# A change to a kernel

A Trainium2 kernel in raw Bass. Each change is traced through the code before it is run; then its result is given, and at the end why.

## The inputs

From the reference program:

~~~python
D_MODEL = 1024
BATCH = 1
SEQ = 512
DEPTH = 1
GRID_W = 64
CTX_LEN = 256
HEAD_DIM = 64
ATTN_HEADS = 8
ATTN_KV_HEADS = 2
GQA_GROUP = ATTN_HEADS // ATTN_KV_HEADS
RET_HEADS = 8
ATTN_WIDTH = ATTN_HEADS * HEAD_DIM
KV_WIDTH = ATTN_KV_HEADS * HEAD_DIM
RET_WIDTH = RET_HEADS * HEAD_DIM
MIX_WIDTH = ATTN_WIDTH + RET_WIDTH
IN_PROJ_WIDTH = ATTN_WIDTH + 2 * KV_WIDTH + 4 * RET_WIDTH
SPLITS = (ATTN_WIDTH, ATTN_WIDTH + KV_WIDTH, ATTN_WIDTH + 2 * KV_WIDTH,
          ATTN_WIDTH + 2 * KV_WIDTH + RET_WIDTH, ATTN_WIDTH + 2 * KV_WIDTH + 2 * RET_WIDTH,
          ATTN_WIDTH + 2 * KV_WIDTH + 3 * RET_WIDTH)
FFN_HIDDEN = -(-8 * D_MODEL // (3 * 256)) * 256
N_MOD = 6
QBLOCK = 128
RET_CHUNK = 128
ROPE_BASE = 10000.0
ATTN_SCALE = HEAD_DIM ** -0.5
EPS = 1e-6
N_MIXERS = 2
N_HY_LAYERS = (DEPTH + N_MIXERS - 1) // N_MIXERS
N_ML_LAYERS = DEPTH // N_MIXERS
SHORT_W = 3
HY_EMB_BANDS = 16
HY_EMB_DIM = 1 + 2 * HY_EMB_BANDS
HY_FILTER_WIDTH = 64
ML_HEADS = 4
def setup_inputs(seed=0):
    out = dict(first_inputs(seed))
    for name, value in second_inputs(seed + 1).items():
        if name != "x":
            out[name + "_2"] = value
    return out
def setup_inputs(seed=0):
    import zlib
    import numpy as np
    out = dict(_drawn_inputs(seed))
    spreads = {}
    factors = {'g_post_mix': 3.685,
     'g_pre_ffn': 2.929,
     'g_post_ffn': 3.753,
     'q_norm_g': 8.0,
     'k_norm_g': 8.0,
     'mod_b_2': 3.708,
     'norm_g_2': 8.0,
     'final_g_2': 19.845,
     'hy_b_in_2': 8.0,
     'hy_sc_b_2': 8.0,
     'hy_f_b1_2': 8.0,
     'hy_f_b2_2': 8.0,
     'hy_f_b3_2': 7.363,
     'hy_freq_2': 8.0,
     'hy_b_out_2': 200.0,
     'ffn_conv_b_2': 58.98}
    for name, (base, spread) in spreads.items():
        noise = np.random.default_rng([zlib.crc32(name.encode()), seed]).standard_normal(out[name].shape)
        drawn = base * np.exp(spread * noise) if base else spread * noise
        out[name] = jnp.asarray(drawn.astype(out[name].dtype))
    for name, factor in factors.items():
        out[name] = (out[name] * factor).astype(out[name].dtype)
    return out
~~~

## The kernel

This version passes the check below. Parts that the changes do not touch are left out, as marked.

~~~python
from contextlib import ExitStack
import numpy as np
import concourse.bass as bass
from concourse import mybir
F32 = mybir.dt.float32
F32R = mybir.dt.float32r
ALU = mybir.AluOpType
ACT = mybir.ActivationFunctionType
P = 128
D = 1024
KT = D // P
L = 512
LC = 256
LA = L + LC
HD = 64
# ... lines 16 to 21 left out
MODU = NCHUNK * KT
GRID_W = 64
ROWS = L // GRID_W
HYF = 64
BANDS = 16
# ... lines 27 to 33 left out
COLS = [("g_pre_mix", KT), ("g_post_mix", KT), ("g_pre_ffn", KT), ("g_post_ffn", KT),
# ... lines 35 to 39 left out
COL = {}
NCOL = 0
for _name, _w in COLS:
    COL[_name] = NCOL
# ... lines 44 to 47 left out
DER = {}
NDER = 0
for _name, _w in DERS:
    DER[_name] = NDER
    NDER += _w
U1 = KT * P
U2 = FFN // 2
FH = FT // 2
# ... lines 56 to 62 stand in the diff
START, ORD, NUNIT, WIDTH = {}, {}, {}, {}
_g, _o = 0, {True: 0, False: 0}
for _name, _n, _w, _s in PHASES:
# ... lines 66 to 70 left out
class Own:
    def __init__(self, eng, sem):
        self.eng, self.sem, self.n, self.i, self.per = eng, sem, 0, None, 0
    def __call__(self, ins):
        ins.then_inc(self.sem, 1)
        self.n += 1
        self.eng.wait_ge(self.sem, self.n if self.i is None else self.base + self.i * self.per + (self.n - self.base))
    def enter(self, i, per):
        self.base, self.i, self.per = self.n, i, per
    def repeat(self, i):
        self.n, self.i = self.base, i
    def leave(self, times):
# ... lines 83 to 89 stand in the diff
        BASE = (nc.sbuf_base + 63) // 64 * 64
        K = 1024
        COLB = 4096
        colt = sb("colt", 0, [P, NCOL])
        o_der = (NCOL * 4 + 63) // 64 * 64
        dert = sb("dert", o_der, [P, NDER])
        assert o_der + NDER * 4 <= COLB
        feat = sb("feat", COLB, [HYF, L])
        o_mat = COLB + 2 * K
        ones = sb("ones", o_mat, [P, P])
        bones = sb("bones", o_mat + 512, [P, P])
        swap = sb("swap", o_mat + 1024, [P, P])
        ident = sb("ident", o_mat + 1536, [P, P])
        o_x = o_mat + 2 * K
        X = sb("X", o_x, [P, KT, L])
        o_raw = o_x + 16 * K
        wraw = sb("wraw", o_raw, [P, RAW, U2])
# ... lines 107 to 109 left out
        o_h = o_t + 20 * K
        H = sb("H", o_h, [P, 2, KT, L], F32R)
        Y = sb("Y", o_h, [P, KT, L])
        o_r = o_h + 32 * K
        assert BASE + o_r + 102 * K <= nc.sbuf_usable_end, (BASE + o_r + 102 * K, nc.sbuf_usable_end)
        sqb = sb("sqb", o_t, [P, 2, L])
        rstd = sb("rstd", o_t + 4 * K, [P, L])
        rstdc = sb("rstdc", o_t + 16 * K, [P, LC])
        accc = sb("accc", o_t + 17 * K, [P, LC])
# ... lines 119 to 129 stand in the diff
        rd = sb("rd", o_r + 16 * K + LA // P * VW * 4, [P, 4, P])
        Dg = sb("Dg", o_r + 16 * K + LA // P * VW * 4, [P, 4, P])
# ... lines 132 to 134 left out
        KR = sb("KR", o_r + 38 * K, [P, NPAIR, LA])
# ... lines 136 to 140 left out
        SQ = sb("SQ", o_r + 75 * K, [P, LA])
# ... lines 142 to 150 left out
        crow_t = sb("crow_t", o_r + 88 * K, [P, 2, D])
        assert 2 * D * 4 <= 8 * K
        qd = sb("qd", o_r + 92 * K, [P, 2, NPAIR, P])
        sink = sb("sink", o_r + 100 * K, [P, D], mybir.dt.bfloat16)
        KD = [[sb("KD00", o_t, [P, 512]), sb("KD01", o_t + 2 * K, [P, 512])],
              [sb("KD10", o_t + 4 * K, [P, 512]), sb("KD11", o_t + 16 * K, [P, 512])]]
        QFB = sb("QFB", o_t, [P, 2, 2, L])
        pr = sb("pr", o_t + 8 * K, [P, 2, L])
        Dm = sb("Dm", o_t + 12 * K, [P, 8, P])
# ... lines 160 to 167 stand in the diff
        sl = sb("sl", o_t, [P, 2, L])
        hv = sb("hv", o_t + 4 * K, [P, 2, L])
# ... lines 170 to 172 left out
        dect = sb("dect", o_h + 16 * K, [P, 2, 4, 512])
# ... lines 174 to 196 left out
        PS = stack.enter_context(nc.psum_tensor("PS", [P, 8, 512], F32))
        def col(name, i=0, n=1):
            return colt[:, COL[name] + i:COL[name] + i + n]
        def der(name, i=0, n=1):
            return dert[:, DER[name] + i:DER[name] + i + n]
        def sem(name):
            return stack.enter_context(nc.semaphore(name))
        s_small = sem("s_small")
        s_feat = sem("s_feat")
        s_x = sem("s_x")
        s_xc = sem("s_xc")
        s_rope = sem("s_rope")
        s_rd = sem("s_rd")
        s_crow = sem("s_crow")
# ... lines 211 to 214 left out
        s_out = sem("s_out")
        wload = [sem(f"wload{i}") for i in range(RAW)]
# ... lines 217 to 224 stand in the diff
        crow_on = sem("crow_on")
        s_act = sem("s_act")
        s_dve = sem("s_dve")
        s_pool = sem("s_pool")
        silu_c = sem("silu_c")
        f_mm, f_arg, f_sin = sem("f_mm"), sem("f_arg"), sem("f_sin")
        n_sq, n_acc, n_ss, n_rt = sem("n_sq"), sem("n_acc"), sem("n_ss"), sem("n_rt")
# ... lines 232 to 235 left out
        m_cols = sem("m_cols")
# ... lines 237 to 290 left out
        def shifted(tap):
            dy, dx = tap // 3 - 1, tap % 3 - 1
# ... lines 293 to 299 stand in the diff
        def totals(k):
            return len([j for j in range(k + 1) if j not in PE_SUMS])
        NH = {0: 0, 1: KT, 3: 2 * KT, 5: 3 * KT, 6: 4 * KT}
        NX = {2: 0, 4: KT}
        def last_tile(eng, k):
            eng.wait_ge(n_x if k in NX else n_h, (NX[k] if k in NX else NH[k]) + KT)
        def root_of(k):
            return rstdc[:, :] if k == 1 else rstd[:, :]
# ... lines 308 to 314 stand in the diff
                eng.wait_ge(n_x if k in NX else n_h, (NX[k] if k in NX else NH[k]) + kt + 1)
        KEY_ORDER = (4, 5, 0, 3, 1, 2)
        KEY_DECAY = (((0, 1), (1, 2)), ((0, 0), (1, 3)), ((0, 0),), ((1, 2),), ((0, 0), (1, 2)), ((0, 0), (1, 2)))
        KEY_BANK = ((3, 6), (3, 6), (7, None), (None, 3), (6, 7), (3, 6))
# ... lines 319 to 331 left out
        MOD_LEAD = 4
# ... lines 333 to 341 stand in the diff
                sp.dma_start(wraw[:, dst_slot, 0:WIDTH[name]], src).then_inc(wload[dst_slot], 16)
            def load_static(name, i):
                g = START[name] + i
                if g >= RAW:
# ... lines 346 to 360 stand in the diff
                    for u in range(RAW):
# ... lines 362 to 380 stand in the diff
                    sp.dma_start(ropet[:, :, :], rope).then_inc(s_rope, 16)
# ... lines 382 to 388 stand in the diff
            sp.dma_start(crow_t[:, 1, :], crow[:, 1]).then_inc(s_crow, 16)
            for i in range(8):
                load_static("w_out", i)
            def load_mod(k):
                sp.wait_ge(m_rd, MOD_B + k - MRING + 1)
                sp.dma_start(mring[k % MRING][:, :], mod_c[k]).then_inc(mload[k % MRING], 16)
            for x in range(2 * FT + 16):
                if x < 2 * FT:
                    load_static("ffn_in", x)
                else:
                    load_static("ffn_out", x - 2 * FT)
                    if x == 2 * FT + 7:
                        sp.wait_ge(w_done, ORD["ffn_out"])
                        sp.dma_start(dect[:, 0, :, :], decay[0]).then_inc(s_dec[0], 16)
                    elif x == 2 * FT + 9:
                        sp.wait_ge(m_rd, MOD_B + MOD_C)
                        sp.dma_start(fwo[0:HYF, :, :], fwout[0]).then_inc(s_hyc, 16)
                        sp.dma_start(fwo[HYF:P, :, :], fwout[1]).then_inc(s_hyc, 16)
# ... lines 407 to 429 left out
        def split_hi(act, name, i, r=None):
            o, g, n = ORD[name] + i, START[name] + i, WIDTH[name]
            k = 0 if r is None else r
            act.wait_ge(wload[g % RAW], k * 16 + 16 * (g // RAW + 1))
            if o >= 2:
                act.wait_ge(w_done, k * RAW + (o - 1))
            nc.scalar.activation(wsp[:, o % 2, 0, 0:n], wraw[:, g % RAW, 0:n], ACT.Copy).then_inc(w_hi, 1)
        def split_lo(dve, name, i, r=None):
            o, g, n = ORD[name] + i, START[name] + i, WIDTH[name]
            k = 0 if r is None else r
            dve.wait_ge(w_hi, k * RAW + (o + 1))
            nc.vector.tensor_tensor(wsp[:, o % 2, 1, 0:n], wraw[:, g % RAW, 0:n],
                                    wsp[:, o % 2, 0, 0:n].bitcast(F32), ALU.subtract).then_inc(w_lo, 1)
        def split_matmuls(pe, o, psum, h, kts, wk0, first, last, ready=None):
            mm = None
            for kt in kts:
# ... lines 446 to 448 left out
                for a, b in ((0, 0), (0, 1), (1, 0)):
                    mm = nc.tensor.matmul(psum, wsp[:, o % 2, a, wk * P:(wk + 1) * P], h[:, b, kt, :],
# ... lines 451 to 488 stand in the diff
                if j == 0:
                    pe.wait_ge(k_w, 1)
                elif j >= 2:
                    pe.wait_ge(k_hp, j - 1 if j <= 4 else j)
                for d in range(2):
                    if t == 0:
                        mm = nc.tensor.matmul(PS[:, b + d, :], fz[:, d, :], fwo[:, d, c * 512:(c + 1) * 512],
                                              start=True, stop=True)
                    else:
                        mm = nc.tensor.matmul(PS[:, b + d, :], feat[:, mt * 256 + par:(mt + 1) * 256:2],
# ... lines 499 to 528 stand in the diff
                    if n == 0:
                        pe.wait_ge(m_cols, 1)
# ... lines 531 to 540 left out
                elif roped(n):
# ... lines 542 to 547 left out
                    if normed_head(n):
                        if n > NV:
                            pe.wait_ge(q_rt, n - NQA + 1)
                        mm = nc.tensor.matmul(PS[:, 5, :], bones[:, :], SQ[:, 0:L], start=True, stop=True)
                        if n == NV:
                            mm = nc.tensor.matmul(PS[:, 6, 0:LC], bones[:, :], SQ[:, L:LA], start=True, stop=True)
# ... lines 554 to 565 left out
            def key_states(i):
# ... lines 567 to 573 left out
                for d, _ in KEY_DECAY[i]:
                    for t in range(NPAIR):
                        mm = nc.tensor.matmul(PS[:, KEY_BANK[i][d], t * P:(t + 1) * P], KD[i % 2][d][:, t * P:(t + 1) * P],
# ... lines 577 to 579 left out
                mm.then_inc(g_st, 1)
# ... lines 581 to 583 left out
            for n in range(22):
                pe.wait_ge(w_lo, ORD["w_in"] + n + 1)
                if n >= 2:
                    pe.wait_ge(q_ev, n - 1)
                if n != 1:
                    mm = latent_part(n)
                if n == 0:
                    pe.wait_ge(w_lo, ORD["w_in"] + 2)
                    latent_part(1)
                if n < NCTX:
                    mm = split_matmuls(pe, ORD["w_in"] + n, PS[:, 2 + n % 2, 0:LC], Hc, range(KT), 0, True, True,
                                       (n_h, KT) if n == 0 else None)
# ... lines 596 to 601 stand in the diff
                    key_states(n - 12)
            aux(21)
            def inner(h):
# ... lines 605 to 613 left out
                for c in range(4):
                    mm = nc.tensor.matmul(PS[:, 4 + h % 2, c * P:(c + 1) * P], KR[lo:lo + HD, t, c * P:(c + 1) * P],
                                          QR[lo:lo + HD, t, c * P:(c + 1) * P], start=True, stop=True)
                mm.then_inc(r_s, 1)
# ... lines 618 to 876 left out
        def _(act):
            own = Own(act, s_act)
            SC = nc.scalar
            def root(k):
                SC.preload_act_table_set("natural_log_exp_and_others")
                if k in PE_SUMS:
                    act.wait_ge(n_acc, acc_base(k + 1))
                else:
                    act.wait_ge(n_ss, totals(k))
                if k >= 2:
                    last_tile(act, k - 1)
                SC.activation(rtmp[:, :], PS[:, 6, :], ACT.Ln, bias=col("eps")).then_inc(n_rt, 1)
                act.wait_ge(n_rt, k + 1)
                SC.activation(rstd[:, :], rtmp[:, :], ACT.Exp, scale=-0.5).then_inc(n_rs, 1)
            def square(q, src, n=L):
                if q >= 2:
                    act.wait_ge(n_acc, acc_base(q // KT) + q % KT - 1)
                SC.activation(sqb[:, q % 2, 0:n], src, ACT.Square).then_inc(n_sq, 1)
# ... lines 895 to 897 left out
            def mod_col(chunk, kt, which=0):
                a = DER["mod"] + 2 * (KT * chunk + kt) + which
# ... lines 900 to 915 stand in the diff
            act.wait_ge(s_xc, 16)
# ... lines 917 to 925 stand in the diff
            SC.activation(rstd[:, :], rtmp[:, :], ACT.Exp, scale=-0.5).then_inc(n_rs, 1)
            SC.activation(rstdc[:, :], accc[:, :], ACT.Exp, scale=-0.5).then_inc(n_rs, 1)
            act.wait_ge(m_arg, 1)
            SC.activation(der("kd", 0, 32), der("kd", 0, 32), ACT.Exp).then_inc(r_kd, 1)
            SC.activation(der("gam", 0, 8), der("lg_p", 0, 8), ACT.Exp, scale=float(P)).then_inc(r_kd, 1)
            split_hi(act, "w_in", 0)
            split_hi(act, "w_in", 1)
            for kt in range(KT):
# ... lines 934 to 939 stand in the diff
                act.wait_ge(q_ss, 1 if m == NV else m - NQA + 2)
                if m == NV:
                    own(SC.activation(RT[:, L:LA], PS[:, 6, 0:LC], ACT.Ln, bias=col("eps")))
                else:
                    act.wait_ge(q_done, rope_count(m))
                own(SC.activation(RT[:, 0:L], PS[:, 5, :], ACT.Ln, bias=col("eps")))
                w_ = LA if m == NV else L
                SC.activation(RT[:, 0:w_], RT[:, 0:w_], ACT.Exp, scale=-0.5).then_inc(q_rt, 1)
            for n in range(22):
                act.wait_ge(w_done, ORD["w_in"] + n + 1)
                if n + 2 < 22:
                    split_hi(act, "w_in", n + 2)
                lat, ctx = PS[:, n % 2, :], PS[:, 2 + n % 2, 0:LC]
# ... lines 953 to 955 left out
                if n < NV:
                    if n >= 2:
# ... lines 958 to 963 stand in the diff
                if roped(n) and n - NV >= 2:
                    act.wait_ge(q_done, rope_count(n) - 1)
                if normed_head(n):
                    g = col("k_g") if n == NV else col("q_g")
# ... lines 968 to 972 left out
                elif n < NG:
                    own(SC.activation(KR[:, n - 6, L:LA], ctx, ACT.Copy, scale=HD**-0.5))
                    SC.activation(RU[:, n % 2, 0:L], lat, ACT.Copy, scale=HD**-0.5).then_inc(q_ev, 1)
                elif n < NQA:
# ... lines 977 to 985 stand in the diff
                elif n in (16, 17):
                    act.wait_ge(s_rd, 16)
                    for t in range(NPAIR):
                        d = n - 16
                        ins = SC.activation(qd[:, d, t, :], rd[:, 2 + d, :], ACT.Exp, scale=der("lg_p", 4 * d + t))
# ... lines 991 to 1100 left out
            for kt in range(KT):
                act.wait_ge(n_x, kt + 1)
                square(3 * KT + kt, X[:, kt, :])
            root(3)
# ... lines 1105 to 1111 stand in the diff
                    act.wait_ge(w_done, i * 4 + (ORD["ffn_in"] + u + 1))
                    if not (last and u >= 2):
# ... lines 1114 to 1117 left out
                    if u % 2 == 0:
                        if not first or u == 2:
                            act.wait_ge(h_val, i * 2 + j)
                        SC.activation(sl[:, j, :], PS[:, u, :], ACT.Silu).then_inc(h_sl, 1)
# ... lines 1122 to 1271 left out
            def last_four(i, last):
                for u in range(4):
# ... lines 1274 to 1277 left out
                    if u % 2:
                        act.wait_ge(n_x, i * 2 + (3 * KT + j + 1))
                        act.wait_ge(n_acc, i * 2 + (acc_base(7) + j - 1))
                        SC.activation(sqb[:, j, :], X[:, i * 2 + j, :], ACT.Square).then_inc(n_sq, 1)
# ... lines 1282 to 1286 left out
        def _(pool):
            own = Own(pool, s_pool)
            PL = nc.gpsimd
            def sums(k, n=L, kts=range(KT)):
                for kt in kts:
                    if kt == KT - 1 and k in LAST_ON_PE:
                        continue
# ... lines 1294 to 1319 stand in the diff
                own(PL.tensor_tensor(absum[:, cs], HP[:, 0, cs], HP[:, 1, cs], ALU.add))
                own(PL.tensor_tensor(absum[:, cs], absum[:, cs], HP[:, 2, cs], ALU.add))
                PL.tensor_tensor(absum[:, cs], absum[:, cs], HP[:, 3, cs], ALU.add).then_inc(k_sum, 1)
# ... lines 1323 to 1334 left out
            pool.wait_ge(w_done, ORD["w_in"] + 10)
            PL.memset(S[:, 0, 0, :, :], 0.0).then_inc(s_zero, 1)
# ... lines 1337 to 1377 left out
        def _(dve):
# ... lines 1379 to 1399 left out
            def residuals(k, src, gain, kts=range(KT)):
                for kt in kts:
                    wait_tile(dve, k, kt)
# ... lines 1403 to 1436 stand in the diff
                own(VE.tensor_scalar(der(name, 0, 8), der(name, 0, 8), -1.0, None, ALU.mult))
            for v in range(4):
# ... lines 1439 to 1444 stand in the diff
            def mod_col(chunk, kt, which=0):
                a = DER["mod"] + 2 * (KT * chunk + kt) + which
# ... lines 1447 to 1454 stand in the diff
                ALU.mult).then_inc(m_gain, 1)
            dve.wait_ge(m_gain, 1)
            scaled(0, X, "a_mix", (0, 1, 2, 3))
            split_lo(dve, "w_in", 0)
            lows(0, 0, H, lambda kt: mod_col(0, kt), X, "a_mix")
# ... lines 1460 to 1474 left out
            def states(i):
# ... lines 1476 to 1478 left out
                for d, c, bank, prev in STATES[i]:
# ... lines 1480 to 1482 left out
                    for e in range(2):
                        rows, _ = head_rows(e)
# ... lines 1485 to 1513 left out
            for n in range(23):
# ... lines 1515 to 1528 left out
                elif m >= 0 and roped(m):
# ... lines 1530 to 1542 left out
                    if not normed_q:
                        VE.tensor_tensor(dst, dst, RM[:, :], ALU.add).then_inc(q_done, 1)
                    else:
                        own(VE.tensor_tensor(dst, dst, RM[:, :], ALU.add))
                        dve.wait_ge(q_rt, 1 if m == NV else m - NQA + 2)
# ... lines 1548 to 1553 stand in the diff
                    states(n - 12)
# ... lines 1555 to 1557 left out
                elif n == 21:
                    key_low(1)
            def modulation_row(m):
                k = m - 16 - MOD_B
                if m > 16:
                    dve.wait_ge(m_rd, m - 16)
                if k < 0:
                    g = START["mod_b"] + m - 16
                    dve.wait_ge(wload[g % RAW], 16 * (g // RAW + 1))
# ... lines 1567 to 1570 left out
                if m < MODU:
                    to, bias, which = dert[:, DER["mod"] + 2 * m:DER["mod"] + 2 * m + 1], col("b_mod", 2 * m), 0
                else:
                    to, bias, which = der("mod2", m - MODU), col("b_mod2", m - MODU), 1
# ... lines 1575 to 1970 left out
def tables():
    f32 = np.float32
    m = np.zeros((4, P, P), f32)
    m[0] = 1.0 / D
    i = np.arange(P)
    m[1] = (i[:, None] // HD == i[None, :] // HD) / f32(HD)
    m[2] = i[:, None] == (i[None, :] // HD) * HD + (i[None, :] + HALF) % HD
    m[3] = np.eye(P)
    n_freq = HD // 4
    inv_freq = (f32(10000.0) ** (-np.arange(n_freq, dtype=f32) / f32(n_freq))).astype(f32)
    tok = np.arange(L)
    ang = np.concatenate([(tok // GRID_W).astype(f32)[:, None] * inv_freq, (tok % GRID_W).astype(f32)[:, None] * inv_freq],
                         axis=1).T
    ang = np.tile(ang, (4, 1))
    sign = np.where(i % HD < HALF, -1.0, 1.0).astype(f32)[:, None]
    rope = np.stack([np.cos(ang), np.sin(ang) * sign], 1).astype(f32)
    d = (i[None, :] - i[:, None]).astype(f32)
    rdist = np.stack([np.maximum(d, 0), np.maximum(-d, 0), np.broadcast_to(i[None, :] + 1, (P, P)),
                      np.broadcast_to(P - i[None, :], (P, P))], 1).astype(f32)
    t = np.linspace(0.0, 1.0, L, dtype=f32)[:, None]
    w = (f32(TWO_PI) * np.arange(L, dtype=f32)[:, None] / f32(L)).astype(f32)
    bands = np.linspace(1e-4, BANDS - 1, BANDS, dtype=f32)[None, :]
    pos = np.ascontiguousarray(np.concatenate([t, np.cos(bands * w), -np.sin(bands * w)], 1).T.astype(f32))
    deltas = np.linspace(np.log(1e-2) / 1.5, np.log(1e-2) / 0.3, D, dtype=f32)
    dec = np.exp(-t * np.abs(deltas)).astype(f32)
    tokens = [np.arange(256 * mt, 256 * mt + 256)[par::2] for par in range(2) for mt in range(2)]
    decay = np.stack([dec[x] for x in tokens]).reshape(4, P, 2, D // 2).transpose(2, 1, 0, 3)
    decay = np.ascontiguousarray(decay)
    freq, mm = np.arange(256), np.arange(256)
    fwd, inv = np.zeros((P, 4, 2, 256)), np.zeros((P, 4, 2, 256))
    for a in range(4):
        th = TWO_PI * np.outer(2 * mm + a // 2, freq) / (2 * L)
        fm = np.cos(th) if a % 2 == 0 else np.sin(th)
        im = 2.0 * fm
        if a % 2 == 0:
            im[:, 0] = 1.0
        else:
            fm[:, 0] = im[:, 0] = (-1.0) ** mm
        fwd[:, a] = fm.reshape(2, P, 256).transpose(1, 0, 2)
        inv[:, a] = im.T.reshape(2, P, 256).transpose(1, 0, 2) / (2 * L) / D
    return dict(mats=m, rope=rope, rdist=rdist, posT=pos, decay=decay, fwd=fwd.astype(f32), inv=inv.astype(f32))
def columns(v):
    return v.reshape(-1, P).T
def units(w_, order=None):
    k, n = w_.shape
    u = w_.reshape(k // P, P, n // P, P).transpose(2, 1, 0, 3)
    if order is not None:
        u = u[order]
    return np.ascontiguousarray(u.reshape(len(u), P, k))
def rows_of(w_):
    return np.ascontiguousarray(w_.T.reshape(-1, P, w_.shape[0]))
# ... lines 2022 to 2024 left out
def kernel(**a):
# ... lines 2026 to 2029 left out
    w_in = a["w_in"][0]
    w_in = np.concatenate([w_in[:, heads], w_in[:, 512:]], 1)
# ... lines 2032 to 2034 left out
    order = [va] + [vr + i for i in range(4)] + [ka] + [kr + i for i in range(4)] + [gr + i for i in range(4)] + \
            [qa + i for i in range(4)] + [qr + i for i in range(4)]
    pair_order = [x for j in range(FT) for x in (j, FT + j)]
    gate_first = [x for j in range(FT) for x in (FT + j, j)]
# ... lines 2039 to 2046 stand in the diff
    def rep(v):
        return np.broadcast_to(v.reshape(1, -1), (P, v.size))
# ... lines 2049 to 2051 left out
    parts = dict(
        g_pre_mix=columns(a["g_pre_mix"][0]), g_post_mix=columns(a["g_post_mix"][0]),
        g_pre_ffn=columns(a["g_pre_ffn"][0]), g_post_ffn=columns(a["g_post_ffn"][0]),
        b_mod=np.repeat(columns(a["b_mod"][0]), 2, 1), b_mod2=columns(a["mod_b_2"][0]),
# ... lines 2056 to 2068 left out
    cols = np.concatenate([parts[name] for name, _ in COLS], 1).astype(np.float32)
    fw = np.zeros((HYF, 3, HYF), np.float32)
    fw[0:2 * BANDS + 1, 0] = a["hy_f_w1_2"][0]
    fw[:, 1] = a["hy_f_w2_2"][0]
    fw[:, 2] = a["hy_f_w3_2"][0]
# ... lines 2074 to 2081 stand in the diff
    waps = {}
    for name, v in weights.items():
        arrays["w_" + name] = np.ascontiguousarray(v)
        waps[name] = nc.dram_tensor("w_" + name, v.shape, F32, kind="ExternalInput").ap()
    out = nc.dram_tensor("out", (P, KT, L), F32, kind="ExternalOutput").ap()
    build(nc, w=waps, out=out, **aps)
# ... lines 2088 to 2090 left out
~~~

## The check

Each version is built for the chip and then run in the instruction-level simulator with its race detector on. The run must end, and the outputs must be finite and agree with the reference within bounds. A version can fail by a data race, a semaphore race, a deadlock, NaN or inf, wrong values, a read of memory that it has not written, or a refusal by the build. The simulator fills memory that was never written with NaN and refuses most reads of bytes that still belong to an earlier tile. The race detector takes semaphore waits and drains, with what follows from them, as order. Queue order serves between TensorE's matmuls and transposes, except in the row-tile case below; on another engine it does not order a compute instruction's write after an earlier compute instruction's read, whatever the distance. It also counts as data races, when nothing orders them, two engines on one PSUM bank and 32-partition quadrant, reads included; two matmuls from different row tiles of one tiling mode into one bank and quadrant; and two Pool instructions in which different Q7 cores both read or both write the same 16 partitions, the cores being counted from each operand's start partition. A wait on an engine's compute instruction covers its earlier compute instructions. Most reads of SBUF or PSUM bytes last written under another tensor's name are refused, padding included.

## Change 1, to the kernel above

~~~diff
--- before.py
+++ after.py
@@ -56,7 +56,9 @@
 MOD_B = 24
 MOD_C = 2 * MODU - 16 - MOD_B
 MRING = 3
-PHASES = [("mod_a", 16, U1, False), ("w_in", 22, U1, True), ("mod_b", MOD_B, U1, False),
+MOD_ORDER = (0, 6, 7, 1, 8, 9, 2, 10, 11, 3, 12, 13, 4, 14, 5, 15)
+MOD_ON_PE = 6
+PHASES = [("mod_a", 4, U1, False), ("w_in", 22, U1, True), ("mod_b", MOD_B, U1, False),
           ("w_out", 8, U1, True), ("ffn_in", 2 * FT, U1, True), ("ffn_out", 16, U2, True),
           ("hy_in", 24, U1, True), ("hy_out", 8, U1, True), ("up", 2 * FT, U1, True), ("down", 16, U2, True)]
 RAW = 4
@@ -83,7 +85,7 @@
         assert self.n - self.base == self.per, (self.n - self.base, self.per)
         self.n = self.base + times * self.per
         self.i = None
-def build(nc, xT, ctxT, cols, mats, w, rope, rdist, crow, mod_c, posT, fw, fwout, decay, fwd, inv, out):
+def build(nc, xT, ctxT, cols, mats, w, rope, rdist, crow, mod_x, mod_c, posT, fw, fwout, decay, fwd, inv, out):
     def sb(name, at, shape, dt=F32):
         return nc.alloc_sbuf_tensor_at(name, shape, dt, offset=BASE + at)
     with ExitStack() as stack:
@@ -119,11 +121,11 @@
         tb = sb("tb", o_t + 6 * K, [P, 4, L])
         acc = sb("acc", o_t + 14 * K, [P, L])
         rtmp = sb("rtmp", o_t + 18 * K, [P, L])
-        posb = sb("posb", o_r + 40 * K, [2 * BANDS + 1, L])
-        fwb = sb("fwb", o_r + 42 * K, [HYF, 3, HYF])
-        fa = sb("fa", o_r + 44 * K, [HYF, L])
-        fk = sb("fk", o_r + 46 * K, [HYF, L])
-        fh = sb("fh", o_r + 48 * K, [HYF, L])
+        posb = sb("posb", o_r + 58 * K, [2 * BANDS + 1, L])
+        fwb = sb("fwb", o_r + 60 * K, [HYF, 3, HYF])
+        fa = sb("fa", o_r + 61 * K, [HYF, L])
+        fk = sb("fk", o_r + 63 * K, [HYF, L])
+        fh = sb("fh", o_r + 65 * K, [HYF, L])
         Hc = sb("Hc", o_r, [P, 2, KT, LC], F32R)
         Xc = sb("Xc", o_r + 16 * K, [P, KT, LC])
         V = sb("V", o_r + 16 * K, [P, LA // P, VW])
@@ -160,8 +162,8 @@
         gsq = sb("gsq", o_t + 16 * K, [P, 2, L])
         PA = sb("PA", o_r + 38 * K, [P, 6, L])
         PB = sb("PB", o_t, [P, 6, L])
-        aprod = sb("aprod", o_r + 50 * K, [P, 2, U1])
-        asum = sb("asum", o_r + 58 * K, [P, 12, P])
+        mfirst = [sb(f"mfirst{i}", o_h + 4 * K * i, [P, U1]) for i in range(8)] + \
+                 [sb(f"mfirst{i}", o_r + 24 * K + 4 * K * (i - 8), [P, U1]) for i in range(8, 12)]
         mring = [sb("mring0", o_t + 8 * K, [P, D]), sb("mring1", o_t + 16 * K, [P, D]), sb("mring2", o_r + 96 * K, [P, D])]
         Ym = sb("Ym", o_r, [P, KT, L])
         hid = sb("hid", o_r, [P, 2, FT, L], F32R)
@@ -217,8 +219,8 @@
         w_hi = sem("w_hi")
         w_lo = sem("w_lo")
         w_done = sem("w_done")
-        a_pr = [sem("a_prD"), sem("a_prP")]
-        a_sum = [sem("a_sumD"), sem("a_sumP")]
+        a_md = sem("a_md")
+        mfirst_on = [sem(f"mfirst_on{i}") for i in range(12)]
         mod_done = sem("mod_done")
         m_rd = sem("m_rd")
         mload = [sem(f"mload{i}") for i in range(MRING)]
@@ -293,7 +295,7 @@
             to = (slice(max(0, -dy), ROWS - max(0, dy)), slice(max(0, -dx), GRID_W - max(0, dx)))
             of = (slice(max(0, dy), ROWS - max(0, -dy)), slice(max(0, dx), GRID_W - max(0, -dx)))
             return to, of
-        PE_SUMS = (3, 5)
+        PE_SUMS = (0, 1, 3, 5)
         LAST_ON_PE = (2, 4, 6, 7)
         def acc_base(k):
             return sum(KT - 1 if j in LAST_ON_PE else KT for j in range(k))
@@ -308,7 +310,7 @@
         def wait_tile(eng, k, kt):
             eng.wait_ge(n_t, KT * k + kt + 1)
         def acc_of(k):
-            return accc[:, :] if k == 1 else acc[:, :]
+            return acc[:, :]
         def wait_buffer(eng, t):
             if t >= 4:
                 k, kt = (t - 4) // KT, (t - 4) % KT
@@ -333,9 +335,10 @@
         def ffn_mods(y):
             first = 5 * (y // 4) + (0, 2, 3, 4)[y % 4]
             return [k for k in range(first, first + (2 if y % 4 == 0 else 1)) if k < MOD_C]
-        OFF_PE = (1, 4, 6, 9, 11, 14)
-        ON_PE = [m for m in range(16) if m not in OFF_PE]
-        MOD_A = len(ON_PE) + 2 * len(OFF_PE)
+        def first_unit(x):
+            return wraw[:, x, 0:U1] if x < RAW else mfirst[x - RAW][:, :]
+        def first_landed(eng, x):
+            eng.wait_ge(wload[x] if x < RAW else mfirst_on[x - RAW], 16)
         @block.sync
         def _(sp):
             def load(name, i, dst_slot, src):
@@ -346,15 +349,14 @@
                     split, ordinal = KIND[g - RAW]
                     if split:
                         sp.wait_ge(w_lo, ordinal + 1)
-                    elif ordinal in OFF_PE:
-                        k = OFF_PE.index(ordinal)
-                        sp.wait_ge(a_pr[0], k + 1 if k < 3 else 2 * k - 1)
-                        if k < 3:
-                            sp.wait_ge(a_pr[1], k + 1)
-                    elif ordinal < 16:
-                        sp.wait_ge(mod_done, ON_PE.index(ordinal) + 1)
+                    elif name == "w_in":
+                        m = MOD_ORDER[ordinal]
+                        if m < MOD_ON_PE:
+                            sp.wait_ge(mod_done, m + 1)
+                        else:
+                            sp.wait_ge(a_md, 2 * (m - MOD_ON_PE + 1))
                     else:
-                        sp.wait_ge(m_rd, ordinal - 16 + 1)
+                        sp.wait_ge(m_rd, ordinal - RAW + 1)
                 load(name, i, g % RAW, w[name][i])
             def load_loop(name, first, times):
                 with sp.Fori(0, times) as i:
@@ -362,19 +364,27 @@
                         sp.wait_ge(w_lo, i * RAW + (ORD[name] + first + u - RAW + 1))
                         load(name, i, (START[name] + first + u) % RAW, w[name][i * RAW + (first + u)])
             sp.dma_start(colt[:, :], cols).then_inc(s_small, 16)
+            for v in range(2):
+                sp.dma_start(crow_t[:, v, :], crow[:, 2 * v]).then_inc(s_crow, 16)
+            def load_first(x):
+                if x < RAW:
+                    load("mod_a", x, x, w["mod_a"][x])
+                else:
+                    sp.dma_start(mfirst[x - RAW][:, :], mod_x[x - RAW]).then_inc(mfirst_on[x - RAW], 16)
+            load_first(0)
+            load_first(1)
+            for j, m in enumerate((ones, bones, swap, ident)):
+                sp.dma_start(m[:, :], mats[j]).then_inc(s_small, 16)
+            load_first(2)
+            for k0 in (0, KT // 2):
+                sp.dma_start(X[:, k0:k0 + KT // 2, :], xT[:, k0:k0 + KT // 2]).then_inc(s_x, 16)
+            for x in range(3, 7):
+                load_first(x)
+            sp.dma_start(Xc[:, :, :], ctxT).then_inc(s_xc, 16)
+            for x in range(7, 16):
+                load_first(x)
             sp.dma_start(posb[:, :], posT).then_inc(s_feat, 16)
             sp.dma_start(fwb[:, :, :], fw).then_inc(s_feat, 16)
-            for j, m in enumerate((ones, bones, swap, ident)):
-                sp.dma_start(m[:, :], mats[j]).then_inc(s_small, 16)
-            for i in range(RAW):
-                load_static("mod_a", i)
-            for i in range(RAW, 16):
-                if i < RAW + 2:
-                    k0 = (i - RAW) * (KT // 2)
-                    sp.dma_start(X[:, k0:k0 + KT // 2, :], xT[:, k0:k0 + KT // 2]).then_inc(s_x, 16)
-                if i == 8:
-                    sp.dma_start(Xc[:, :, :], ctxT).then_inc(s_xc, 16)
-                load_static("mod_a", i)
             for i in range(22):
                 load_static("w_in", i)
                 if i == 0:
@@ -382,7 +392,6 @@
                 if i == 6:
                     sp.wait_ge(n_h, 2 * KT)
                     sp.dma_start(rd[:, :, :], rdist).then_inc(s_rd, 16)
-                    sp.dma_start(crow_t[:, 0, :], crow[:, 0]).then_inc(s_crow, 16)
             for i in range(MOD_B):
                 load_static("mod_b", i)
             sp.wait_ge(r_q, NPAIR)
@@ -451,38 +460,27 @@
                                           start=first and kt == kts[0] and (a, b) == (0, 0),
                                           stop=last and kt == kts[-1] and (a, b) == (1, 0))
             return mm
-        def mod_a_multiply(eng, ops, e, i, which):
-            m = OFF_PE[i]
-            eng.wait_ge(wload[m % RAW], 16 * (m // RAW + 1))
-            a = DER["silu_c"] + which
-            ops.tensor_tensor(aprod[:, e, :].rearrange("p (k n) -> p k n", n=P),
-                              wraw[:, m % RAW, 0:U1].rearrange("p (k n) -> p k n", n=P),
-                              dert[:, a:a + 3 * KT - 2:3].unsqueeze(2).to_broadcast([P, KT, P]),
-                              ALU.mult).then_inc(a_pr[e], 1)
         @block.tensor
         def _(pe):
             def filter_layer(l):
                 if l:
                     pe.wait_ge(f_sin, l)
                 k = 2 * BANDS + 1 if l == 0 else HYF
-                nc.tensor.matmul(PS[0:HYF, 6, :], fwb[0:k, l, :], posb[:, :] if l == 0 else fh[:, :],
+                nc.tensor.matmul(PS[0:HYF, 4, :], fwb[0:k, l, :], posb[:, :] if l == 0 else fh[:, :],
                                  start=True, stop=True).then_inc(f_mm, 1)
             def modulation(m):
-                pe.wait_ge(wload[m % RAW], 16 * (m // RAW + 1))
+                x = MOD_ORDER.index(m)
+                first_landed(pe, x)
                 for kt in range(KT):
-                    mm = nc.tensor.matmul(PS[:, 7, 2 * m:2 * m + 2], wraw[:, m % RAW, kt * P:(kt + 1) * P],
+                    mm = nc.tensor.matmul(PS[:, 7, 2 * m:2 * m + 2], first_unit(x)[:, kt * P:(kt + 1) * P],
                                           dert[:, DER["silu_c"] + 3 * kt:DER["silu_c"] + 3 * kt + 2],
                                           start=kt == 0, stop=kt == KT - 1)
                 mm.then_inc(mod_done, 1)
             def total(k):
                 pe.wait_ge(n_acc, acc_base(k + 1))
-                n = LC if k == 1 else L
-                mm = nc.tensor.matmul(PS[:, 5 if k == 1 else 6, 0:n], ones[:, :], acc_of(k), start=True,
-                                      stop=k not in LAST_ON_PE)
-                if k in LAST_ON_PE:
-                    pe.wait_ge(n_sq, KT * (k + 1))
-                    mm = nc.tensor.matmul(PS[:, 6, :], ones[:, :], sqb[:, (KT - 1) % 2, :], start=False, stop=True)
-                mm.then_inc(n_ss, 1)
+                nc.tensor.matmul(PS[:, 6, :], ones[:, :], acc[:, :], start=True, stop=False)
+                pe.wait_ge(n_sq, KT * (k + 1))
+                nc.tensor.matmul(PS[:, 6, :], ones[:, :], sqb[:, (KT - 1) % 2, :], start=False, stop=True).then_inc(n_ss, 1)
             def filter_tile(j):
                 c, t, b = j // 4, j % 4, filter_bank(j)
                 par, mt = t // 2, t % 2
@@ -499,30 +497,24 @@
                                               fwo[0:HYF, d, c * 512:(c + 1) * 512], start=True, stop=True)
                 mm.then_inc(k_h, 1)
             def squares_total(k, kts=range(KT)):
-                pe.wait_ge(n_rt, k)
+                if k >= 2:
+                    pe.wait_ge(n_rt, k)
+                bank, n = (5, LC) if k == 1 else (6, L)
                 for kt in kts:
                     q = k * KT + kt
                     pe.wait_ge(n_sq, q + 1)
-                    nc.tensor.matmul(PS[:, 6, :], ones[:, :], sqb[:, q % 2, :], start=kt == 0,
+                    nc.tensor.matmul(PS[:, bank, 0:n], ones[:, :], sqb[:, q % 2, 0:n], start=kt == 0,
                                      stop=kt == KT - 1).then_inc(n_acc, 1)
-            pe.wait_ge(s_feat, 32)
+            pe.wait_ge(silu_c, 1)
+            modulation(0)
             pe.wait_ge(s_small, 80)
-            filter_layer(0)
-            pe.wait_ge(silu_c, 1)
-            for n, m in enumerate(ON_PE):
-                modulation(m)
-                if n in (2, 5):
-                    filter_layer((n + 1) // 3)
-            pe.wait_ge(f_arg, 3)
-            total(0)
-            total(1)
-            for which in range(2):
-                for i in range(len(OFF_PE)):
-                    pe.wait_ge(a_sum[0 if which == 0 or i >= 3 else 1],
-                               i + 1 if i < 3 else 2 * i - 2 + which)
-                    c = 2 * OFF_PE[i] + which
-                    nc.tensor.matmul(PS[:, 7, c:c + 1], asum[:, 2 * i + which, :], der("one"), start=True,
-                                     stop=True).then_inc(mod_done, 1)
+            modulation(1)
+            squares_total(0)
+            modulation(2)
+            modulation(3)
+            squares_total(1)
+            modulation(4)
+            modulation(5)
             def aux(n):
                 if n < NV:
                     pe.wait_ge(q_ev, n + 1)
@@ -596,6 +588,10 @@
                 mm.then_inc(w_done, 1)
                 if n:
                     aux(n - 1)
+                if n in (1, 3, 5):
+                    if n == 1:
+                        pe.wait_ge(s_feat, 32)
+                    filter_layer(n // 2)
                 if 11 <= n < 17:
                     key_transposes(n - 11)
                 if 12 <= n < 18:
@@ -900,16 +896,14 @@
                 return dert[:, a:a + 1]
             def mod2_col(chunk, kt):
                 return der("mod2", KT * chunk + kt)
-            act.wait_ge(s_small, 80)
+            act.wait_ge(s_small, 16)
             SC.activation(der("silu_c", 0, 3 * KT), col("c", 0, 3 * KT), ACT.Silu).then_inc(silu_c, 1)
+            act.wait_ge(s_crow, 32)
+            for v in range(2):
+                SC.activation(crow_t[:, v, :], crow_t[:, v, :], ACT.Silu).then_inc(crow_on, 1)
             SC.activation(der("lg_f", 0, 8), col("dec_f", 0, 8), ACT.Exp).then_inc(m_lg, 1)
             SC.activation(der("lg_b", 0, 8), col("dec_b", 0, 8), ACT.Exp).then_inc(m_lg, 1)
             SC.activation(der("lg_p", 0, 8), col("dec_p", 0, 8), ACT.Exp).then_inc(m_lg, 1)
-            for l in range(3):
-                act.wait_ge(f_arg, l + 1)
-                if l:
-                    act.wait_ge(f_mm, l + 1)
-                SC.activation((fh if l < 2 else feat)[:, :], fa[:, :], ACT.Sin).then_inc(f_sin, 1)
             act.wait_ge(s_x, 32)
             for kt in range(KT):
                 square(kt, X[:, kt, :])
@@ -917,9 +911,9 @@
             for kt in range(KT):
                 square(KT + kt, Xc[:, kt, :], LC)
             SC.preload_act_table_set("natural_log_exp_and_others")
-            act.wait_ge(n_ss, 1)
+            act.wait_ge(n_acc, KT)
             SC.activation(rtmp[:, :], PS[:, 6, :], ACT.Ln, bias=col("eps")).then_inc(n_rt, 1)
-            act.wait_ge(n_ss, 2)
+            act.wait_ge(n_acc, 2 * KT)
             SC.activation(accc[:, :], PS[:, 5, 0:LC], ACT.Ln, bias=col("eps")).then_inc(n_rt, 1)
             act.wait_ge(n_rt, 1)
             act.wait_ge(n_rt, 2)
@@ -934,6 +928,9 @@
                 high(0, kt, H[:, 0, kt, :], mod_col(0, kt))
             for kt in range(KT):
                 high(1, kt, Hc[:, 0, kt, :], mod_col(0, kt, 1), LC)
+            def filter_sine(l):
+                act.wait_ge(f_arg, l + 1)
+                SC.activation((fh if l < 2 else feat)[:, :], fa[:, :], ACT.Sin).then_inc(f_sin, 1)
             def root_of_head(m):
                 if not normed_head(m):
                     return
@@ -958,6 +955,8 @@
                         act.wait_ge(v_tr, n - 1)
                     own(SC.activation(VT[:, n % 2, 0:L], lat, ACT.Copy))
                     SC.activation(VT[:, n % 2, L:LA], ctx, ACT.Copy).then_inc(q_ev, 1)
+                    if n in (2, 4):
+                        filter_sine(n // 2 - 1)
                     continue
                 if n in (NV, NQA):
                     SC.preload_act_table_set("natural_log_exp_and_others")
@@ -977,9 +976,8 @@
                     SC.activation(G[:, n - NG, :], lat, ACT.Silu).then_inc(q_ev, 1)
                 else:
                     SC.activation(RU[:, n % 2, 0:L], lat, ACT.Copy).then_inc(q_ev, 1)
-                if n == 12:
-                    act.wait_ge(s_crow, 16)
-                    SC.activation(crow_t[:, 0, :], crow_t[:, 0, :], ACT.Silu).then_inc(crow_on, 1)
+                if n == 6:
+                    filter_sine(2)
                 elif n == 15:
                     act.wait_ge(r_u, 1)
                     SC.activation(Dm[:, :, :], Dm[:, :, :], ACT.Exp).then_inc(r_e, 1)
@@ -1105,7 +1103,7 @@
             split_hi(act, "ffn_in", 1)
             for kt in range(KT):
                 high(3, kt, H[:, 0, kt, :], mod_col(3, kt))
-            act.wait_ge(s_crow, 32)
+            act.wait_ge(s_crow, 48)
             SC.activation(crow_t[:, 1, :], crow_t[:, 1, :], ACT.Silu).then_inc(crow_on, 1)
             def ffn_four(i, first, last):
                 for u in range(4):
@@ -1294,26 +1292,12 @@
                     q = k * KT + kt
                     pool.wait_ge(n_sq, q + 1)
                     if kt == 0:
-                        if k >= 2:
+                        if k > 2:
                             pool.wait_ge(n_ss, totals(k - 1))
                         PL.tensor_copy(acc_of(k), sqb[:, q % 2, 0:n]).then_inc(n_acc, 1)
                     else:
                         pool.wait_ge(n_acc, acc_base(k) + kt)
                         PL.tensor_tensor(acc_of(k), acc_of(k), sqb[:, q % 2, 0:n], ALU.add).then_inc(n_acc, 1)
-            def mod_a_product(i):
-                if i:
-                    pool.wait_ge(a_sum[1], i)
-                mod_a_multiply(pool, PL, 1, i, 1)
-                pool.wait_ge(a_pr[1], i + 1)
-                pm = aprod[:, 1, :]
-                own(PL.tensor_tensor(pm[:, 0:512], pm[:, 0:512], pm[:, 512:1024], ALU.add))
-                own(PL.tensor_tensor(pm[:, 0:256], pm[:, 0:256], pm[:, 256:512], ALU.add))
-                PL.tensor_tensor(asum[:, 2 * i + 1, :], pm[:, 0:128], pm[:, 128:256], ALU.add).then_inc(a_sum[1], 1)
-            pool.wait_ge(silu_c, 1)
-            for i in range(3):
-                mod_a_product(i)
-            sums(0)
-            sums(1, LC)
             def abs_sum(c):
                 cs = slice(c * 512, (c + 1) * 512)
                 pool.wait_ge(k_max, c + 1)
@@ -1403,34 +1387,33 @@
                     VE.tensor_tensor(X[:, kt, :], X[:, kt, :], tb[:, kt % 4, :], ALU.add).then_inc(n_x, 1)
                     if kt:
                         scaled(k, src, gain, [kt + 3])
-            own(VE.memset(der("one"), 1.0))
-            count = [0]
-            def mod_a_product(i, which):
-                if count[0]:
-                    dve.wait_ge(a_sum[0], count[0])
-                count[0] += 1
-                mod_a_multiply(dve, VE, 0, i, which)
-                dve.wait_ge(a_pr[0], count[0])
-                VE.tensor_reduce(asum[:, 2 * i + which, :], aprod[:, 0, :].rearrange("p (k n) -> p n k", n=P),
-                                 mybir.AxisListType.X, ALU.add).then_inc(a_sum[0], 1)
-            dve.wait_ge(s_small, 80)
-            dve.wait_ge(silu_c, 1)
-            for l in range(3):
-                mod_a_product(l, 0)
+            def first_modulations(m):
+                x = MOD_ORDER.index(m)
+                first_landed(dve, x)
+                for which in range(2):
+                    done = 2 * (m - MOD_ON_PE) + which
+                    if done:
+                        dve.wait_ge(a_md, done)
+                    VE.tensor_tensor_reduce(sink[:, :], first_unit(x), crow_t[:, which, :], 1.0,
+                                            col("b_mod", 2 * m + which), ALU.mult, ALU.add,
+                                            dert[:, DER["mod"] + 2 * m + which:DER["mod"] + 2 * m + which + 1]
+                                            ).then_inc(a_md, 1)
+            def filter_argument(l):
                 dve.wait_ge(f_mm, l + 1)
                 if l:
                     dve.wait_ge(f_sin, l)
                 b = ("fb1", "fb2", "fb3")[l]
-                own(VE.tensor_scalar(fa[:, :], PS[0:HYF, 6, :], colt[0:HYF, COL[b]:COL[b] + 1],
+                own(VE.tensor_scalar(fa[:, :], PS[0:HYF, 4, :], colt[0:HYF, COL[b]:COL[b] + 1],
                                      colt[0:HYF, COL["freq"]:COL["freq"] + 1], ALU.add, ALU.mult))
                 own(VE.tensor_scalar(fk[:, :], fa[:, :], float(1 / TWO_PI), MAGIC, ALU.mult, ALU.add))
                 own(VE.tensor_scalar(fk[:, :], fk[:, :], MAGIC, None, ALU.subtract))
                 for part in (PI_A, PI_B, PI_C):
                     own(stt(fa[:, :], fk[:, :], -part, fa[:, :]))
                 VE.tensor_scalar(fa[:, :], fa[:, :], PI_SAFE, -PI_SAFE, ALU.min, ALU.max).then_inc(f_arg, 1)
-            for i in range(3, len(OFF_PE)):
-                for which in range(2):
-                    mod_a_product(i, which)
+            dve.wait_ge(crow_on, 2)
+            for m in range(MOD_ON_PE, 9):
+                first_modulations(m)
+            dve.wait_ge(s_small, 80)
             own(VE.tensor_tensor(centre[:, :], ident[:, :], bones[:, :], ALU.subtract))
             dve.wait_ge(m_lg, 3)
             for name in ("lg_f", "lg_b", "lg_p"):
@@ -1439,6 +1422,8 @@
                 ins = VE.tensor_scalar(der("kd", 8 * v, 8), der("lg_f" if v < 2 else "lg_b", 0, 8), col("key_pos", v), None,
                                        ALU.mult)
             ins.then_inc(m_arg, 1)
+            for m in range(9, 16):
+                first_modulations(m)
             def mod_pair(chunk, which):
                 a = DER["mod"] + 2 * KT * chunk + which
                 return dert[:, a:a + 2 * KT - 1:2]
@@ -1447,8 +1432,10 @@
                 return dert[:, a:a + 1]
             def mod2_col(chunk, kt):
                 return der("mod2", KT * chunk + kt)
-            dve.wait_ge(mod_done, MOD_A)
-            VE.tensor_tensor(der("mod", 0, 32), PS[:, 7, 0:32], col("b_mod", 0, 32), ALU.add).then_inc(m_cols, 1)
+            dve.wait_ge(a_md, 2 * (16 - MOD_ON_PE))
+            dve.wait_ge(mod_done, MOD_ON_PE)
+            VE.tensor_tensor(der("mod", 0, 2 * MOD_ON_PE), PS[:, 7, 0:2 * MOD_ON_PE], col("b_mod", 0, 2 * MOD_ON_PE),
+                             ALU.add).then_inc(m_cols, 1)
             dve.wait_ge(m_cols, 1)
             own(stt(der("a_mix", 0, KT), mod_pair(1, 0), 1.0, col("g_pre_mix", 0, KT), ALU.add, ALU.mult))
             stt(der("a_ctx", 0, KT), mod_pair(1, 1), 1.0, col("g_pre_mix", 0, KT), ALU.add,
@@ -1548,6 +1535,8 @@
                         if m == NV:
                             own(VE.tensor_tensor(KA[:, L:LA], RU[:, m % 2, L:LA], RT[:, L:LA], ALU.mult))
                         VE.tensor_tensor(dst, dst, RT[:, 0:L], ALU.mult).then_inc(q_done, 1)
+                if n in (2, 4, 6):
+                    filter_argument(n // 2 - 1)
                 if 11 <= n < 17:
                     key_decays(n - 11)
                 if 13 <= n < 18:
@@ -2039,8 +2028,10 @@
     hy_order = [x for j in range(KT) for x in (KT + j, 2 * KT + j)] + list(range(KT))
     mod1 = units(a["w_mod"][0])
     rows = np.concatenate([rows_of(a["w_mod"][0])[16:], rows_of(a["mod_w_2"][0])])
+    rows_a = rows_of(a["w_mod"][0])
+    first = np.stack([mod1[m] if m < MOD_ON_PE else rows_a[m] for m in MOD_ORDER])
     weights = dict(
-        mod_a=mod1[:16], mod_b=rows[:MOD_B], w_in=units(w_in, order),
+        mod_a=first[:RAW], mod_b=rows[:MOD_B], w_in=units(w_in, order),
         w_out=units(w_out), ffn_in=units(a["w_ffn_in"][0], pair_order), ffn_out=half_units(a["w_ffn_out"][0]),
         hy_in=units(a["hy_w_in_2"][0], hy_order), hy_out=units(a["hy_w_out_2"][0]),
         up=units(a["ffn_w_up_2"][0], gate_first), down=half_units(a["ffn_w_down_2"][0]))
@@ -2074,8 +2065,8 @@
     def tiles(x):
         return np.ascontiguousarray(x[0].T.reshape(KT, P, -1).transpose(1, 0, 2))
     f_out = a["hy_f_wout_2"][0].reshape(HYF, 2, D)
-    arrays = dict(xT=tiles(a["x"]), ctxT=tiles(a["ctx"]), cols=cols, fw=fw, mod_c=rows[MOD_B:],
-                  crow=np.stack([rep(a["c"][0]), rep(a["c_2"][0])], 1), fwout=np.stack([f_out, np.repeat(f_out[:, 1:], 2, 1)]), **tables())
+    arrays = dict(xT=tiles(a["x"]), ctxT=tiles(a["ctx"]), cols=cols, fw=fw, mod_x=first[RAW:], mod_c=rows[MOD_B:],
+                  crow=np.stack([rep(a["c"][0]), rep(a["c_2"][0]), rep(a["c_ctx"])], 1), fwout=np.stack([f_out, np.repeat(f_out[:, 1:], 2, 1)]), **tables())
     arrays = {k: np.ascontiguousarray(v) for k, v in arrays.items()}
     nc = bacc.Bacc("TRN2", target_bir_lowering=False, num_devices=1, dynamic_dma_scratch_size=1024)
     aps = {k: nc.dram_tensor(k, v.shape, F32, kind="ExternalInput").ap() for k, v in arrays.items()}
~~~

### Trace

1. The diff, hunk by hunk.
   - Constants: MOD_ORDER, MOD_ON_PE = 6, `mod_a` shrinks from 16 units to 4.
   - `build` takes `mod_x`.
   - `posb`, `fwb`, `fa`, `fk`, `fh` move to o_r + 58K..67K.
   - `aprod`/`asum` are replaced by twelve `mfirst` tiles at o_h and o_r + 24K..40K.
   - Semaphores: `a_pr`/`a_sum` are replaced by `a_md` and `mfirst_on[12]`.
   - PE_SUMS gains 0 and 1; `acc_of` always gives `acc`.
   - SP: new slot-release waits and a new opening DMA order; crow rows 0 and 2 load first.
   - PE: the filter moves to bank 4, only six modulations stay in bank 7, square totals go to banks 6 and 5, filter layers run after n = 1, 3, 5.
   - ACT: first wait becomes `s_small, 16`; two crow Silus, sines at n = 2, 4, 6, `s_crow` 48.
   - Pool: products and sums 0 and 1 are removed; the guard is `k > 2`.
   - DVE: ten `first_modulations`, filter arguments at n = 2, 4, 6, a shorter bank 7 read.
   - Host: `first`, `mod_x`, third crow row.

2. Slot release. MOD_ORDER[0..3] = 0, 6, 7, 1. Loads of w_in 0..3 wait for `mod_done` 1, `a_md` 2, `a_md` 4, `mod_done` 2. Those are the last readers of slots 0..3. START["w_in"] is 4, so unit 0 asks `wload[0]` for 32: 16 from `load_first(0)` and 16 from its own load, which is issued after the first was consumed. `mod_b` ordinals now start at 4, and `ordinal - RAW + 1` gives 1 for the first. The counts agree.

3. Do the `mfirst` tiles collide with H or Xc? Tiles 0..7 fill o_h..o_h + 32K exactly; tiles 8..11 fill o_r + 24K..40K. Xc is 8·256·4 = 8 KiB, at 16K..24K, and Hc lies at 0..16K. H is filled from `mod_col`, made ready behind `a_md` 20 and `mod_done` 6, so all ten DVE units and all six PE units have been read by then. KR at 38K is written from w_in on, later still. This closes on `dve.wait_ge(a_md, 2 * (16 - MOD_ON_PE))` and the `mod_done` wait after it.

4. The square totals. For q >= 2 ACT waits n_acc acc_base(q//KT) + q%KT - 1: q = 2 waits 1, q = 8 waits 7, q = 15 waits 14. Each covers the matmul that read the same sqb half. PE increments n_acc once per matmul, 8 then 16; the Ln reads wait for KT and 2·KT. Bank 6 holds 512 columns and bank 5 holds 256, with start on kt 0 and stop on kt 7. For k < 2 nothing earlier in these banks needs an n_rt wait, since the filter has left bank 6. n_ss no longer counts k = 0 and 1, and totals(2) = 1 matches. Pool's dropped wait at k = 2 would have been totals(1) = 0, so it orders nothing.

5. The two-sided modulation. m = 6 is x = 1, slot `wraw[:, 1]`, waiting `wload[1]` 16. The first reduction waits for no `a_md`, the second for 1, the last (m = 15, which 1) for 19. `sink` is rewritten only after the previous increment. Bias is `col("b_mod", 2m + which)`, and the DVE writes mod columns 12..31 while the PE part writes 0..11. The host gives rows of transposed weight for m >= 6 and units below, so the values match. `sink` ends at o_r + 102K, inside the asserted range.

6. The crow rows. `s_crow` sees two DMAs, and ACT waits for their full sum, 32. The third is issued much later, after `sp.wait_ge(r_q, NPAIR)`, and ACT waits 48. `crow_t[:, 1]` overlaps `qd` at 92K, but `qd` is first written at n = 16, after `a_md` 20. crow_on now reaches 2 early and 3 for the second condition. Any DVE wait on `crow_on` before the mod2 rows is in left-out lines. Those rows belong to the FFN stretch, where ACT's `h_sl` increments follow the Silu, but the left-out lines cannot be checked.

7. Filter placement. PE layer 0 follows n = 1, argument 0 is DVE n = 2, sine 0 ACT n = 2, layer 1 PE n = 3, and so on up to sine 2 at n = 6. f_mm, f_arg and f_sin chain strictly, so no cycle shows. The other tenants of bank 4 and of 58K..67K around n = 5 and 6 are in left-out lines. No finding rests on them.

8. The opening waits on ACT. Before: `act.wait_ge(s_small, 80)`, the sum of colt and four matrices. Now: `act.wait_ge(s_small, 16)`. SP issues `sp.dma_start(colt[:, :], cols).then_inc(s_small, 16)`, then two crow rows and two mod_a units, then `sp.dma_start(m[:, :], mats[j]).then_inc(s_small, 16)` four times. Does SP wait between the colt DMA and the matrix DMAs? No: `load_first` has no wait, and neither do the crow loads. Five DMAs on one semaphore can thus be in flight together.

9. Does queue order rescue it? The Trainium skill's DMA page says completion is not FIFO per issuing engine, that a DMA's increment is made of per-engine parts, and that with two DMAs in flight on one semaphore a wait for the first's total can pass before its data landed. Here a value of 16 may be made of part of colt's increments and part of those of `ones`, or wholly of a matrix's. The wait therefore does not identify the colt transfer, while `col("c", 0, 3 * KT)` is read directly after it.

10. Does any other line order colt for ACT? The Silu of `c` is ACT's first compute, with no further wait. The `s_crow` 32 wait comes later and concerns other DMAs. PE's `silu_c` leans on this wait. PE and DVE wait `s_small` 80 too, but later and on their own engines. Other shared counts are waited in full, such as s_feat 32, s_x 32, s_crow 32 then 48. Only this partial wait is left unordered.

11. Weighing. The slot counts, square totals and buffers close; bank 4 and the filter bytes are partly unseen. The one fault in printed lines is the partial wait on `s_small`, met at ACT's first instruction on every schedule. The detector should meet it as a wait that different increments can satisfy; the possible unordered read of colt follows from it. The forecast is a semaphore race, with some chance that the checker treats the DMAs of one queue as ordered.

Verdict before the run: it fails with a semaphore race (chance of passing: 27 in 100).

### Result

The version failed with a semaphore race.

~~~text
SemaphoreRace: Activation (I-4724) waits for semaphore $100 s_small >= 16, which can be met by SP (I-160) (incremented it to 16) and also by SP (I-167) (incremented it to 64): on hardware the wait may pass after either.
~~~

## Trying a fix

Steps 8 and 9 found it: ACT's `s_small` wait for 16 is meant for colt (likely I-160), but an unordered matrix DMA (likely I-167) can meet it. SP must await colt first, keeping the total of 80. `crow_on` from step 6 is changed too: one increment restores old counts.

~~~diff
--- before.py
+++ after.py
@@ -374,4 +374,5 @@
             load_first(0)
             load_first(1)
+            sp.wait_ge(s_small, 16)
             for j, m in enumerate((ones, bones, swap, ident)):
                 sp.dma_start(m[:, :], mats[j]).then_inc(s_small, 16)
@@ -900,6 +901,5 @@
             SC.activation(der("silu_c", 0, 3 * KT), col("c", 0, 3 * KT), ACT.Silu).then_inc(silu_c, 1)
             act.wait_ge(s_crow, 32)
-            for v in range(2):
-                SC.activation(crow_t[:, v, :], crow_t[:, v, :], ACT.Silu).then_inc(crow_on, 1)
+            SC.activation(crow_t[:, :, :], crow_t[:, :, :], ACT.Silu).then_inc(crow_on, 1)
             SC.activation(der("lg_f", 0, 8), col("dec_f", 0, 8), ACT.Exp).then_inc(m_lg, 1)
             SC.activation(der("lg_b", 0, 8), col("dec_b", 0, 8), ACT.Exp).then_inc(m_lg, 1)
@@ -1411,5 +1411,5 @@
                     own(stt(fa[:, :], fk[:, :], -part, fa[:, :]))
                 VE.tensor_scalar(fa[:, :], fa[:, :], PI_SAFE, -PI_SAFE, ALU.min, ALU.max).then_inc(f_arg, 1)
-            dve.wait_ge(crow_on, 2)
+            dve.wait_ge(crow_on, 1)
             for m in range(MOD_ON_PE, 9):
                 first_modulations(m)
~~~

The matrix increments now follow SP's own wait for colt, so they come after the increments that ACT counts, and both waits for 80 still reach their sum. `crow_on` is 1 after the early Silu and 2 after the late one, as before the change. No cycle is added, since colt waits for nothing. The main risk is a fault the first one hid, in bank 4 or the moved filter bytes, some of whose other users are not printed. Chance of passing: 66 in 100.

The patched version passed the check.

The run confirms that SP's wait closes the race; the patched version was not run on a chip. The wait orders more than needed: it holds back the matrices and every later SP load until `colt` has landed, giving up that overlap. A separate semaphore for `colt`, near `s_small = sem("s_small")`, would keep it. The `crow_on` hunk guesses at left-out waits; no run tested it alone.

## Why change 1 failed

The rule comes from the Trainium skill's DMA page: completion is not FIFO per issuing engine, and with two DMAs in flight on one semaphore a wait for the first's total can pass before its data landed. Before the change, ACT's wait for 80 needed all five.

By that page a chip can be harmed: ACT's Silu may read a partly landed `colt` (not run).

The trace in hindsight. The forecast was right. Steps 8 to 10 decided it. Recounted and correct: `wload[0]` at 32, `n_acc` 1, 7 and 14, the last reduction's `a_md` wait 19, `totals(2)` = 1. The result settles step 11's doubt that the DMAs of one queue might count as ordered: here, on one semaphore and with no wait between them, they do not. Step 6 (the DVE wait on `crow_on`) and step 7 (other tenants of bank 4 and of 58K to 67K) rested on left-out lines. The patched version leaves the parts of step 7 alone and passes, so the check raised nothing there. It changes the `crow_on` counts, so its pass does not show whether they were a fault.

To carry over. When a change lowers a wait on a DMA semaphore below the sum of all DMAs that may be in flight on it, the count no longer identifies one load; check that every increment the wait does not count is ordered after the wait or after the increments it counts, as by a wait for that load on the issuing engine before the other DMAs, or that the load has a semaphore of its own.
